# A change to a kernel

A Trainium2 kernel in Tile. Each change is traced through the code before it is run; then its result is given, and at the end why.

## The inputs

From the reference program:

~~~python
D_MODEL = 1024
BATCH = 1
SEQ = 256
DEPTH = 1
D_MIX = 512
N_BRANCH = 3
GLA_HEADS = 4
GLA_DK = 64
GLA_DV = 128
GLA_RANK = 16
GLA_TAU = 16.0
GLA_CHUNK = 64
POOL_WINDOWS = (2, 4, 8, 16)
POOL_GROUPS = 4
POOL_GC = D_MIX // POOL_GROUPS
MOBA_HEADS = 8
MOBA_DH = D_MIX // MOBA_HEADS
MOBA_BLOCK = 256
MOBA_TOPK = 3
MOBA_QBLOCK = 128
D_FF = -(-8 * D_MODEL // (3 * 256)) * 256
EPS = 1e-6
NEG = -1e30
IN_SIZES = (GLA_HEADS * GLA_DK, GLA_HEADS * GLA_DK, GLA_HEADS * GLA_DV, GLA_RANK,
            GLA_HEADS * GLA_DV, D_MIX, D_MIX, D_MIX, D_MIX, N_BRANCH * D_MODEL)
D_IN = sum(IN_SIZES)
CHUNK = 64
NEG_BIG = -1e30
HG_HEADS = 8
HG_DK = 128
HG_DV = 128
HG_QK = HG_HEADS * HG_DK
HG_W = HG_HEADS * HG_DV
ML_HEADS = 4
ML_DQK = 128
ML_DV = 256
ML_CONV = 4
ML_QK = ML_HEADS * ML_DQK
ML_W = ML_HEADS * ML_DV
MB_HEADS = 16
MB_P = 64
MB_GROUPS = 4
MB_N = 128
MB_CONV = 4
MB_W = MB_HEADS * MB_P
MB_CONV_DIM = MB_W + 2 * MB_GROUPS * MB_N
D_FF_2 = 2816
FFN_CONV = 3
def setup_inputs(seed=0):
    out = dict(first_inputs(seed))
    for name, value in second_inputs(seed + 1).items():
        if name != "x":
            out[name + "_2"] = value
    return out
def setup_inputs(seed=0):
    import zlib
    import numpy as np
    out = dict(_drawn_inputs(seed))
    spreads = {}
    factors = {'hg_norm_g_2': 7.161,
     'ml_conv_b_2': 8.0,
     'ml_norm_g_2': 7.109,
     'mb_conv_b_2': 6.664,
     'mb_d_2': 4.949,
     'mb_norm_g_2': 3.735,
     'ffn_conv_b_2': 6.475,
     'norm2_g_2': 5.228}
    for name, (base, spread) in spreads.items():
        noise = np.random.default_rng([zlib.crc32(name.encode()), seed]).standard_normal(out[name].shape)
        drawn = base * np.exp(spread * noise) if base else spread * noise
        out[name] = jnp.asarray(drawn.astype(out[name].dtype))
    for name, factor in factors.items():
        out[name] = (out[name] * factor).astype(out[name].dtype)
    return out
~~~

## The kernel

This version passes the check below. Parts that the changes do not touch are left out, as marked.

~~~python
from contextlib import ExitStack
import numpy as np
import concourse.bass as bass
import concourse.tile as tile
from concourse import mybir
F32 = mybir.dt.float32
F32R = mybir.dt.float32r
U32 = mybir.dt.uint32
I32 = mybir.dt.int32
AF = mybir.ActivationFunctionType
ALU = mybir.AluOpType
AX = mybir.AxisListType
T = 256
D = 1024
KT = 8
DFF = 2816
FT = DFF // 128
EPS = 1e-6
NEG = -1e30
LV = (1, 2, 4, 8, 16)
KB = {8: 6, 16: 8, 256: 3, 384: 4, 512: 3}
WBUF = dict(wr=2, wh=3, wl=3)
NBIG = 10
BW = 2112
PP = 4
MOBA_H = 8
NPOW = 1
CUTS = lambda n: (4, 4)
NFIRST = 3
N2 = 3
FIRSTCUT = {2: 4, 3: 2}
WARM = 42
AH0 = 4
FN = 0
MID = [("mv", 0), ("qk", 0), ("mv", 1), ("qk", 1), ("mv", 2), ("qk", 2), ("mv", 3), ("qk", 3), ("mo", 0), ("mo", 1), ("mo", 2), ("mo", 3), ("xbc", 0), ("xbc", 1), ("xbc", 2), ("xbc", 3), ("xbc", 4), ("z", 0), ("xbc", 5), ("z", 1), ("xbc", 6), ("z", 2), ("xbc", 7), ("z", 3)]
MID_ML = ("xbc", 0)
# ... lines 37 to 66 left out
CONST, CONST_OFF, ALIBI = _const_arrays()
def _vec_list(i):
    f = np.float32
    def ch(a):
        a = np.asarray(a).reshape(-1)
        return a.reshape(-1, 128).T
    def taps(a):
        a = np.asarray(a)
        a = a.reshape(a.shape[-2], -1, 128)
        return a.transpose(2, 1, 0).reshape(128, -1)
# ... lines 77 to 99 left out
VEC_W = dict(gla_b_g=2, gla_norm=1,
# ... lines 101 to 103 left out
VEC_OFF = {}
# ... lines 105 to 108 left out
VEC_N = _at
# ... lines 110 to 112 left out
PW = 2144
WW = 2176
PIECES = []
PIECE_AT = {}
def _add(key, mat, k0, nk, c0, nc):
    PIECE_AT[key] = len(PIECES)
    PIECES.append((mat, k0, nk, c0, nc))
def _plan():
    def src(blk, name):
        return ("w_in", IN1[name]) if blk == "1" else ("w_in_2", IN2[name])
    def cm(blk, name, js):
        mat, c0 = src(blk, name)
        for j in js:
            _add((blk + name, j), mat, 0, 8, c0 + 256 * j, 256)
    def tm(blk, name, js):
        mat, c0 = src(blk, name)
        for j in js:
            _add((blk + name, j), mat, 4 * (j % 2), 4, c0 + 512 * (j // 2), 512)
    def tail(blk, wo, fg, fu, up0, wd):
        for j in range(4):
            _add((blk + "wo", j), wo, 4 * (j % 2), 4, 512 * (j // 2), 512)
        for j in range(11):
            _add((blk + "fg", j), fg, 0, 8, 256 * j, 256)
            _add((blk + "fu", j), fu, 0, 8, up0 + 256 * j, 256)
        for j in range(2):
            for s in range(6):
                _add((blk + "wd", j, s), wd, 4 * s, min(4, FT - 4 * s), 512 * j, 512)
# ... lines 140 to 167 left out
BIG = {PIECE_AT[k] for b in "12" for k in ((b + "wo", 3), (b + "fg", 0), (b + "fu", 0))} | {PIECE_AT["2hi", 0]}
# ... lines 169 to 175 left out
    for n, (mat, k0, nk, c0, nc) in enumerate(PIECES):
# ... lines 177 to 195 left out
class Prog:
    def __init__(self, ctx, tc, A):
        self.tc, self.nc, self.A = tc, tc.nc, A
        e = ctx.enter_context
        self.cp = e(tc.tile_pool(name="cp", bufs=1))
        self.wp = e(tc.tile_pool(name="wp", bufs=3))
        e(tc.tile_pool(name="pd", bufs=1)).tile([128, 48], F32, name="padw")
        self.big = e(tc.tile_pool(name="big", bufs=NBIG))
        self.hp = e(tc.tile_pool(name="hp", bufs=1))
        self.wk = e(tc.tile_pool(name="wk", bufs=2))
        self.pp = e(tc.tile_pool(name="pp", bufs=PP, space=bass.MemoryType.PSUM))
        self.dp = e(tc.tile_pool(name="dp", bufs=1, space=bass.MemoryType.DRAM))
        self.mx = e(tc.tile_pool(name="mx", bufs=8 - PP, space=bass.MemoryType.PSUM))
# ... lines 209 to 214 left out
    def urgent(self, f, *a):
        with self.tc.high_priority():
            return f(*a)
    def name(self, s="t"):
        self.n += 1
        return f"{s}{self.n}"
    def b8(self, dt=F32, w=2048):
        return self.big.tile([128, BW], dt, tag="b8", name=self.name("b"))[:, :w]
    def w1(self, w=256):
        return self.wk.tile([128, w], F32, tag=f"k{w}", name=self.name("k"), bufs=KB[w])
    def hold(self):
        return self.wk.tile([128, 512], F32, tag="hold", name=self.name("hold"), bufs=2)
    def ps(self):
        return self.mx.tile([128, 512], F32, tag="mx", name=self.name("m"))
    def pps(self):
        return self.pp.tile([128, 512], F32, tag="pp", name=self.name("pp"))
    def v(self, name, j=0, n=1):
        o, w = VEC_OFF[name]
        return self.vec[:, o + j:o + j + n]
    def c(self, name):
        o, w = CONST_OFF[name]
        return self.const[:, o:o + w]
    def act(self, out, in_, func=AF.Copy, **k):
        return self.nc.scalar.activation(out=out, in_=in_, func=func, **k)
    def tt(self, out, a, b, op):
        return self.nc.vector.tensor_tensor(out=out, in0=a, in1=b, op=op)
    def stt(self, out, a, s, b, op0, op1):
        return self.nc.vector.scalar_tensor_tensor(out=out, in0=a, scalar=s, in1=b, op0=op0, op1=op1)
    def ts(self, out, a, s1, s2, op0, op1=None):
        if op1 is None:
            return self.nc.vector.tensor_scalar(out, a, s1, None, op0=op0)
        return self.nc.vector.tensor_scalar(out, a, s1, s2, op0=op0, op1=op1)
    def mm(self, out, lhsT, rhs, start=True, stop=True):
        return self.nc.tensor.matmul(out, lhsT=lhsT, rhs=rhs, start=start, stop=stop)
    def split(self, src, hi, lo, scale=None):
        self.act(hi, src, AF.Copy, scale=1.0 if scale is None else scale)
        if scale is None:
            self.tt(lo, src, hi.bitcast(F32), ALU.subtract)
        else:
            self.stt(lo, src, scale, hi.bitcast(F32), ALU.mult, ALU.subtract)
    def tick(self):
        for f in self.pend:
            f()
        self.pend = []
        for g in list(self.bg):
            if next(g, self) is self:
                self.bg.remove(g)
    def drain(self, gens=None):
        for g in list(self.bg) if gens is None else gens:
            for _ in g:
                pass
            if g in self.bg:
                self.bg.remove(g)
    def start(self, *gens):
        def run():
            for g in gens:
                yield from g
        g = run()
        self.bg.append(g)
        return g
    def setup(self):
        nc, A = self.nc, self.A
        self.x = self.cp.tile([128, 2, D], F32, name="x")
        self.const = self.cp.tile([128, CONST.shape[1]], F32, name="const")
        self.vec = self.cp.tile([128, VEC_N], F32, name="vecs")
        self.wg2 = self.cp.tile([16, 256], F32, name="wg2")
        self.mhalf = self.cp.tile([128, 16], F32, name="mhalf")
        self.warm = self.wk.tile([128, 1024], mybir.dt.bfloat16, tag="junk", name="warm", bufs=1)[:, :128]
        self.nc.vector.memset(self.warm, 0.0)
        self.nc.vector.memset(self.mhalf, -0.5)
        self.ones = self.cp.tile([128, 128], F32, name="ones")
        self.nc.vector.memset(self.ones, 1.0)
        self.sg = self.cp.tile([128, 16], F32, name="sgain")
        self.ident = self.c("ident")
        self.cp.tile([128, 16], F32, name="pad")
    def load_first(self):
        nc, A = self.nc, self.A
        xg = self.b8(w=KT + KT * T)
        self.pre, self.xt = xg[:, :KT], xg[:, KT:].rearrange("p (k t) -> p k t", k=KT)
        xt = self.xt
        xh, xl = self.r8()
        bufs = [self.buffers(0), self.buffers(1)]
        cols = [slice(512 * k, 512 * k + 512) for k in range(4)]
        def load_w(k, q):
            q.dma_start(out=bufs[k // 4][0][:, cols[k % 4]], in_=A["w"][k // 4, :, cols[k % 4]])
        for k in range(KT):
            s = slice(KT + T * k if k else 0, KT + T * k + T)
            nc.sync.dma_start(out=xg[:, s], in_=A["xt"][:, s])
            load_w(k, nc.sync if k > 1 else nc.scalar)
        self.act(self.sg[:, 12:13], self.mhalf[:, 0:1], AF.Square)
        ps = self.ps()
        for _ in range(WARM):
            self.mm(ps[:, :128], self.warm, self.warm)
        self.fetched = 2
        y = [self.pps() for _ in range(2)]
        for k in range(KT):
            raw, hi, lo = bufs[k // 4]
            c = cols[k % 4]
            g = self.pre[:, k:k + 1]
            if k:
                self.act(xh[:, k], xt[:, k], scale=g)
            else:
                self.ts(xh[:, k], xt[:, k], g, None, ALU.mult)
            self.act(hi[:, c], raw[:, c])
            self.stt(xl[:, k], xt[:, k], g, xh[:, k].bitcast(F32), ALU.mult, ALU.subtract)
            self.tt(lo[:, c], raw[:, c], hi[:, c].bitcast(F32), ALU.subtract)
            for i, (a, w) in enumerate(((xh, hi), (xl, hi), (xh, lo))):
                for t in range(2):
                    self.mm(y[t], a[:, k, 128 * t:128 * t + 128], w[:, c], start=k == 0 and i == 0,
                            stop=k == KT - 1 and i == 2)
        self.fetch(4)
        for t in range(2):
            nc.sync.dma_start(out=self.x[:, t], in_=A["x"][128 * t:128 * t + 128])
        nc.sync.dma_start(out=self.const, in_=A["const"])
        self.fetch(5)
        nc.sync.dma_start(out=self.vec, in_=A["vec"])
        nc.sync.dma_start(out=self.wg2, in_=A["wg2"])
        return xh, xl, y
    def load_consts(self):
        self.ts(self.sg[:, 0:1], self.v("gla_norm"), 0.5, None, ALU.mult)
        self.ts(self.sg[:, 1:2], self.v("hg_norm"), 0.5, None, ALU.mult)
        self.ts(self.sg[:, 2:4], self.v("ml_norm", 0, 2), 0.5, None, ALU.mult)
        self.ts(self.sg[:, 4:12], self.v("mb_norm", 0, 8), 0.25, None, ALU.mult)
    def load_gains(self, j, n):
        g = self.b8(w=n * D)
        self.nc.gpsimd.dma_start(out=g, in_=self.A["gains"][:, D * j:D * (j + n)].to_broadcast([128, n * D]))
        return [g[:, D * i:D * i + D] for i in range(n)]
    def buffers(self, n):
        raw = self.wp.tile([128, PW], F32, tag="wr", name=f"wr{n}", bufs=WBUF["wr"])
        if n in BIG:
            return raw, self.b8(F32R), self.b8(F32R)
        return (raw, *(self.wp.tile([128, WW], F32R, tag=g, name=f"{g}{n}", bufs=WBUF[g]) for g in ("wh", "wl")))
    def fetch(self, upto):
        while self.fetched < min(upto, len(PIECES)):
            n = self.fetched
            mat, k0, nk, c0, ncol = PIECES[n]
            w = nk * ncol
            raw, hi, lo = self.buffers(n)
            cut = lambda m: [(w * i // m, w * (i + 1) // m) for i in range(m)]
            for a, b in cut(FIRSTCUT.get(n, 1)):
                self.nc.sync.dma_start(out=raw[:, a:b], in_=self.A["w"][n, :, a:b])
            hc, lc = CUTS(n)
            for a, b in cut(hc):
                self.act(hi[:, a:b], raw[:, a:b])
            for a, b in cut(lc):
                self.tt(lo[:, a:b], raw[:, a:b], hi[:, a:b].bitcast(F32), ALU.subtract)
            self.split_w[n] = tuple(t[:, :w].rearrange("p (k c) -> p k c", k=nk) for t in (hi, lo))
            self.fetched += 1
    def piece(self, key, ahead=2):
        n = PIECE_AT[key]
        self.fetch(n + 1 + ahead)
        return self.split_w.pop(n)
    def three(self, out, pairs, start=True, stop=True, low=0):
        n = len(pairs)
        k = 0
        for i in (0, 1, 2) if low == 0 else (0, 2, 1):
            for (ah, al), (bh, bl) in pairs:
                a, b = ((ah, bh), (ah, bl), (al, bh))[i]
                self.mm(out, a, b, start=start and k == 0, stop=stop and k == 3 * n - 1)
                k += 1
    def mm_tm(self, out, X, t, w, k0=0, start=True, stop=True):
        s = slice(128 * t, 128 * t + 128)
        self.three(out, [((X[0][:, k0 + k, s], X[1][:, k0 + k, s]), (w[0][:, k], w[1][:, k]))
                         for k in range(w[0].shape[1])], start, stop, 1)
    def proj_cm(self, key, X, done):
        wh, wl = self.piece(key)
        nk, ncol = wh.shape[1], wh.shape[2]
        xh, xl = X
        for c0 in range(0, ncol // 128, 2):
            ps = self.pps().rearrange("p (c t) -> p c t", c=2)
            for c in range(2):
                s = slice(128 * (c0 + c), 128 * (c0 + c + 1))
                self.three(ps[:, c], [((wh[:, k, s], wl[:, k, s]), (xh[:, k], xl[:, k])) for k in range(nk)])
            done(ps, c0)
        self.tick()
    def proj_tm(self, name, j, X, done):
        if j % 2 == 0:
            self.open[name] = [self.pps() for _ in range(2)]
        w = self.piece((name, j))
        for t in range(2):
            self.mm_tm(self.open[name][t], X, t, w, 4 * (j % 2), j % 2 == 0, j % 2 == 1)
        if j % 2:
            done(self.open.pop(name), slice(256 * j - 256, 256 * j + 256))
        self.tick()
    def proj_tm_all(self, key, X, done):
        w = self.piece(key)
        n = w[0].shape[2]
        ps = [self.pps()[:, :n] for _ in range(2)]
        for t in range(2):
            self.mm_tm(ps[t], X, t, w)
        done(ps)
        self.tick()
    def rsq(self, src, mul, total=False):
        n = src.shape[1]
        if total:
            s = self.w1(16)
# ... lines 411 to 425 left out
    def square_sum(self, src, out):
        w = src.shape[1]
        junk = self.wk.tile([128, 512], F32, tag="junk", name=self.name("junk"), bufs=1)
        self.nc.scalar.activation(out=junk[:, :w], in_=src, func=AF.Square, accum_out=out)
    def to_km(self, src, gain, t, hi, lo, scale=None):
        n = src.shape[1] // 128
        one = gain.shape[1] == 1
        s = slice(128 * t, 128 * t + 128)
        parts = []
        for q in range(0, n, 4):
            part = src[:, 128 * q:128 * q + 512]
            if scale is not None:
                hn = self.w1(512)
                if q:
                    self.act(hn, part, scale=scale)
                else:
                    self.ts(hn, part, scale, None, ALU.mult)
                part = hn
            parts.append(part)
        def stage():
            banks = []
            for part in parts:
                ps = self.ps().rearrange("p (k t) -> p k t", k=4)
                for k in range(4):
                    self.nc.tensor.transpose(ps[:, k], part[:, 128 * k:128 * k + 128], self.ident)
                banks.append(ps)
            for b, ps in enumerate(banks):
                q = 4 * b
                if one:
                    self.split(ps, hi[:, q:q + 4, s], lo[:, q:q + 4, s], scale=gain)
                else:
                    for k in range(4):
                        self.split(ps[:, k], hi[:, q + k, s], lo[:, q + k, s], scale=gain[:, q + k:q + k + 1])
        return stage
    def mean_square(self, src, out):
        junk = self.wk.tile([128, 512], F32, tag="junk", name=self.name("junk"), bufs=1)
        self.nc.scalar.activation(out=junk[:, :src.shape[1]], in_=src, func=AF.Square, scale=D ** -0.5, accum_out=out)
    def power(self, a):
        r = self.w1(16)[:, :1]
        self.nc.gpsimd.tensor_tensor(out=r, in0=a, in1=self.mhalf[:, :1], op=ALU.pow)
        return r
    def x_rstd(self, t):
        ss = self.w1(8)
        for q in range(2):
            self.mean_square(self.x[:, t, 512 * q:512 * q + 512], ss[:, q:q + 1])
        self.ts(ss[:, 2:3], ss[:, 1:2], ss[:, 0:1], EPS, ALU.add, ALU.add)
        return self.power(ss[:, 2:3])
    def first_h(self, r, rb, h):
        yield
        ps = self.ps()
        for t in range(2):
            d = self.w1()
            self.ts(d[:, :128], self.ident, r[t], None, ALU.mult)
            self.mm(ps[:, 128 * t:128 * t + 128], self.ones, d[:, :128])
        self.act(rb, ps[:, :T])
        for k in range(0, KT, 2):
            x = self.xt[:, k:k + 2]
            self.tt(x, x, rb[:, None, :].to_broadcast([128, 2, T]), ALU.mult)
            for i in (k, k + 1):
                self.split(self.xt[:, i], h[0][:, i], h[1][:, i], scale=self.pre[:, i:i + 1])
            yield
    def post_norm(self, t, yg, a):
        r = self.power(a)
        for q in range(2):
            s = slice(512 * q, 512 * q + 512)
            self.stt(self.x[:, t, s], yg[:, s], r, self.x[:, t, s], ALU.mult, ALU.add)
    def pre_half(self, t, q, buf, gain, ss):
        s = slice(512 * q, 512 * q + 512)
        self.mean_square(self.x[:, t, s], ss[:, q:q + 1])
        self.tt(buf[:, s], self.x[:, t, s], gain[:, s], ALU.mult)
    def pre_norm(self, t, buf, ss, h):
        self.ts(ss[:, 2:3], ss[:, 1:2], ss[:, 0:1], EPS, ALU.add, ALU.add)
        r = self.power(ss[:, 2:3])
        self.ts(buf[:, 0:512], buf[:, 0:512], r, None, ALU.mult)
        self.act(buf[:, 512:1024], buf[:, 512:1024], scale=r)
        s = slice(128 * t, 128 * t + 128)
        def stage():
            for q in (0, 4):
                ps = self.ps().rearrange("p (k t) -> p k t", k=4)
                for k in range(4):
                    self.nc.tensor.transpose(ps[:, k], buf[:, 128 * (q + k):128 * (q + k) + 128], self.ident)
                self.split(ps, h[0][:, q:q + 4, s], h[1][:, q:q + 4, s])
        return stage
    def new_h(self):
        def one(nm):
            t = self.hp.tile([128, 2048], F32R, tag=nm, name=self.name(nm), bufs=1)
            return t.rearrange("p (k t) -> p k t", k=KT)
        return one("hhi"), one("hlo")
    def new_at(self, n):
        at = []
        for _ in range(n):
            a = self.b8()[:, :1536].rearrange("p (h c) -> p h c", h=4)
            self.nc.gpsimd.memset(a, 0.0)
            at.append(a)
        return at
    def r8(self, n=8):
        if n == 4:
            a = self.b8(F32R).rearrange("p (s k t) -> p s k t", s=2, k=4)
            return a[:, 0], a[:, 1]
        return tuple(self.b8(F32R).rearrange("p (k t) -> p k t", k=n) for _ in range(2))
    def decay_levels(self, order, where, per, Q, K, Fd, at, tots):
        nc = self.nc
        nh = len(order)
        lv = self.c("lvl").rearrange("p (l c) -> p l c", l=6)
        av = self.hold()[:, :64 * nh].rearrange("p (g c) -> p g c", c=32)
        fl = lambda a: a.rearrange("p c t -> p (c t)")
        def banks(n, width, body):
            for s0 in range(0, nh, n):
                pv = self.ps()[:, :2 * n * width].rearrange("p (g c) -> p g c", c=width)
                for i in range(n):
                    body(pv, i, *where(order[s0 + i]))
                yield s0, pv
        def small(q):
            def body(pv, i, p, c):
                for t in range(2):
                    for j in range(4):
                        s = slice(128 * t + 32 * j, 128 * t + 32 * j + 32)
                        self.mm(pv[32 * j:32 * j + 32, 2 * i + t], K[p, c, s], q[p, c, s])
            return banks(per, 32, body)
# ... lines 545 to 558 left out
                def body(pv, i, p, c):
                    for t in range(2):
                        for b in range(2):
                            s = 128 * t + 64 * b
                            self.mm(pv[64 * b:64 * b + 32, 2 * i + t], K[p, c, s:s + 32], Q[p, c, s + 32:s + 64])
# ... lines 564 to 567 left out
                def body(pv, i, p, c):
                    for t in range(2):
                        s = 128 * t
                        self.mm(pv[0:64, 2 * i + t], K[p, c, s:s + 64], Q[p, c, s + 64:s + 128])
# ... lines 572 to 575 left out
                def body(pv, i, p, c):
                    self.mm(wide(pv)[:, i], K[p, c, 0:128], Q[p, c, 128:256])
# ... lines 578 to 595 left out
    def place(self, at, s0, p0, np_, c0, src):
        k, n = src.shape[1] // 2, src.shape[2]
        d = at[s0 // 4][p0:p0 + np_, s0 % 4:s0 % 4 + k].rearrange("p h (b c) -> p h b c", b=3)
        self.act(d[:, :, 0:3:2, c0:c0 + n], src.rearrange("p (h b) c -> p h b c", b=2))
# ... lines 600 to 627 left out
    def silu2(self, out, src):
        w = 1
        for n in src.shape[1:]:
            w *= n
        th = self.w1(512 if w > 256 else 256)[:, :w]
        t3 = th if len(src.shape) == 2 else th.rearrange("p (a b) -> p a b", a=src.shape[1])
        self.act(t3, src, AF.Tanh, scale=0.5)
        self.stt(out, t3, 1.0, src, ALU.add, ALU.mult)
    def silu_tm(self, dst):
        def done(ps, c):
            for t in range(2):
                self.silu2(dst[:, t, c], ps[t])
        return done
# ... lines 641 to 670 left out
        def turn(c):
            turned[c] = []
            for s in prob.pop(c):
                tp = self.ps()
                for j in range(3):
                    nc.tensor.transpose(tp[:, 128 * j:128 * j + 128], s[:, 128 * j:128 * j + 128], self.ident)
                pt = self.w1(384)
                self.act(pt, tp[:, :384])
                turned[c].append(pt)
        def values(c):
            pts = turned.pop(c)
            po = self.ps()
            for t, o, ts in ((0, slice(0, 256), slice(0, 256)), (1, slice(128, 256), slice(256, 384))):
                for i, p in enumerate(rows):
                    h = 2 * c + i
                    self.mm(po[p, o], v[:, t, 64 * h:64 * h + 64], pts[i][:, ts], start=t == 0, stop=t == 1)
            self.split(po[:, :T], OH[:, c], OL[:, c])
# ... lines 688 to 702 left out
        src, lag = u, 1
# ... lines 704 to 724 left out
        ps = self.ps()
# ... lines 726 to 736 left out
    def gates(self, b, gkey, h):
        G = self.b8().rearrange("p (k t) -> p k t", k=8)
        for j in range(4):
            self.proj_cm((gkey, 4 * b + j), h,
                         lambda ps, c0, j=j: self.act(G[:, 2 * j:2 * j + 2], ps, AF.Tanh, scale=0.5))
        return G
    def branch(self, G, nm, Y, mixed=None):
        first = self.mix is None
        if first:
            self.mix = self.b8().rearrange("p (k t) -> p k t", k=8)
        per = 4 if Y[0].shape[1] == 4 else 2
        def done(ps, c0, j):
            n = per * j + c0
            acc = self.mix[:, n:n + 2]
            if first:
                self.stt(acc, G[:, n:n + 2], 1.0, ps, ALU.add, ALU.mult)
            else:
                t3 = self.w1(512).rearrange("p (a b) -> p a b", a=2)
                self.stt(t3, G[:, n:n + 2], 1.0, ps, ALU.add, ALU.mult)
                self.tt(acc, acc, t3, ALU.add)
            if mixed:
                self.split(acc, mixed[0][:, n:n + 2], mixed[1][:, n:n + 2], scale=0.5)
        for j in range(8 // per):
            self.proj_cm((nm, j), Y, lambda ps, c0, j=j: done(ps, c0, j))
    def out_tiles(self, key, M, half, chain):
        w, y = {}, {}
        def go(j, t):
            q, last = j // 2, j % 2 == 1
            if j not in w:
                w[j] = self.piece((key, j), ahead=AH0 if j == 0 else 0)
            if not last:
                y[t, q] = self.pps()
            self.mm_tm(y[t, q], M, t, w[j], 4 * last, not last, last)
            if last:
                half(t, q, y[t, q])
        for j in range(4):
            go(j, 0)
        stage = self.urgent(chain, 0)
        self.fetch(self.fetched + FN)
        for j in range(4):
            if j == 3:
                stage()
            go(j, 1)
        return lambda: self.urgent(chain, 1)
    def down_tiles(self, key, f, half, chain):
        for j in range(2):
            w, stage = {}, None
            y = [self.pps() for _ in range(2)]
            todo = [(s, t) for s in range(6 if j == 0 else 3) for t in range(2)]
            if j:
                todo += [(s, t) for t in range(2) for s in range(3, 6)]
            for s, t in todo:
                if stage and s == 5:
                    stage()
                k0 = 4 * s
                if s not in w:
                    w[s] = self.piece((key, j, s), ahead=2 if j == 0 or s < 3 else 5 - s)
                nk = w[s][0].shape[1]
                self.three(y[t], [((f[k0 + k][0][:, 128 * t:128 * t + 128], f[k0 + k][1][:, 128 * t:128 * t + 128]),
                                   (w[s][0][:, k], w[s][1][:, k])) for k in range(nk)], s == 0, s == 5, 1)
                if s == 5:
                    half(t, j, y[t])
                    if j and t == 0:
                        stage = self.urgent(chain, 0)
                        self.fetch(self.fetched + 1)
        return lambda: self.urgent(chain, 1)
    def first_tm(self, keys, h, psum, done, rest):
        w = {}
        for t in range(2):
            for i, k in enumerate(keys):
                if t == 0:
                    w[k] = self.piece(k, ahead=0)
                ps, k0 = psum(k, t)
                self.mm_tm(ps, h, t, w[k], k0, k0 == 0, k0 + w[k][0].shape[1] == KT)
                for f in self.pend:
                    f()
                s = done(k, t, ps)
                self.pend = [s] if s else []
                if t == 0 and i == 0:
                    stage = rest()
            if t == 0:
                stage()
    def turn(self, store, k, t, ps):
        s = self.w1()
        self.act(s, ps)
        def stage():
            if t == 0:
                store[k] = self.ps().rearrange("p (c t) -> p c t", c=2)
            for c in range(2):
                self.nc.tensor.transpose(store[k][:, c, 128 * t:128 * t + 128], s[:, 128 * c:128 * c + 128],
                                         self.ident)
        return stage
    def ffn(self, blk, h, gate, up, rest):
        f, st, got = [], {}, {}
        keys = [(blk + "fg", 0), (blk + "fu", 0), (blk + "fg", 1), (blk + "fu", 1)][:NFIRST]
        ps = {}
        def psum(k, t):
            if t == 0:
                ps[k] = self.pps()
            return ps[k][:, T * t:T * t + T], 0
        self.first_tm(keys, h, psum, lambda k, t, ps: self.turn(st, k, t, ps), rest)
        def pair(j):
            t = self.w1(512)
            self.tt(t.rearrange("p (a b) -> p a b", a=2), got.pop(("fg", j)), got.pop(("fu", j)), ALU.mult)
            if len(f) % 8 == 0:
                self.fcur = (self.b8(F32R), self.b8(F32R))
            o = 256 * (len(f) % 8)
            hi, lo = self.fcur[0][:, o:o + 512], self.fcur[1][:, o:o + 512]
            self.split(t, hi, lo)
            for c in range(2):
                f.append((hi[:, 256 * c:256 * c + 256], lo[:, 256 * c:256 * c + 256]))
        def late():
            for n, k in enumerate(keys):
                kind, j = k[0][1:], k[1]
                got[kind, j] = (gate, up)[n % 2](st[k], j)
                if n % 2:
                    pair(j)
# ... lines 854 to 858 left out
                def done(ps, c0):
                    self.tick()
                    got[kind, j] = ev(ps, j)
# ... lines 862 to 865 left out
    def block1(self, xg):
# ... lines 867 to 871 left out
        r = [self.cp.tile([128, 1], F32, name=f"r0_{t}") for t in range(2)]
        def ev_v(dst):
            def done(ps, c):
                for t in range(2):
                    self.act(dst[:, t, c], ps[t], scale=r[t])
            return done
# ... lines 878 to 886 left out
        def ev_mq(ps, j):
            for c in range(2):
                self.stt(mq[:, 2 * j + c], ps[:, c], self.const[:, o + 2 * j + c:o + 2 * j + c + 1], rb, ALU.mult, ALU.mult)
# ... lines 890 to 905 left out
        gt = self.wk.tile([128, 2, 16], F32, tag="g1", name="g1", bufs=1)
        def ev_gr(ps, j):
            for t in range(2):
                if j:
                    self.act(gt[:, t], ps[t][:, 248:264])
                    self.silu2(gr[:, t, 264:512], ps[t][:, :248])
                else:
                    self.silu2(gr[:, t, 0:264], ps[t])
        self.proj_tm_all(("1gr", 1), h, lambda ps: ev_gr(ps, 1))
        gd = self.start(self.gla_decay(gt, Fd))
        self.proj_tm_all(("1gr", 0), h, lambda ps: ev_gr(ps, 0))
        self.proj_cm(("1gq", 0), h, lambda ps, c0: self.act(GQ, ps, scale=0.125))
        self.proj_cm(("1gk", 0), h, lambda ps, c0: self.act(GK, ps))
        self.drain([gd])
        wh = lambda hh: (slice(64 * (hh % 2), 64 * (hh % 2) + 64), hh // 2)
        order = (0, 2, 1, 3)
        gla = self.start(
# ... lines 923 to 927 left out
        G = self.gates(2, "1gt", h)
# ... lines 929 to 932 left out
        G = self.gates(1, "1gt", h)
        self.drain([pool])
        self.branch(G, "1brb", yb)
        G = self.gates(0, "1gt", h)
# ... lines 937 to 939 left out
        post, pre = self.load_gains(0, 2)
        h = self.new_h()
        buf = self.b8().rearrange("p (t c) -> p t c", t=2)
        ss = [[self.w1(8) for _ in range(2)] for _ in range(2)]
        def half(t, q, y):
            s = slice(512 * q, 512 * q + 512)
            self.mean_square(y, ss[t][0][:, q:q + 1])
            self.tt(buf[:, t, s], y, post[:, s], ALU.mult)
        def chain(t):
            a = ss[t][0]
            self.ts(a[:, 2:3], a[:, 1:2], a[:, 0:1], EPS, ALU.add, ALU.add)
            self.post_norm(t, buf[:, t], a[:, 2:3])
            for q in range(2):
                self.pre_half(t, q, buf[:, t], pre, ss[t][1])
            return self.pre_norm(t, buf[:, t], ss[t][1], h)
        def gate(ps, j):
            s3 = self.w1(512).rearrange("p (a b) -> p a b", a=2)
            self.act(s3, ps, AF.Silu)
            return s3
        rest = self.out_tiles("1wo", mixed, half, chain)
        f = self.ffn("1", h, gate, lambda ps, j: ps, rest)
        post1, pre1 = self.load_gains(2, 2)
        h = self.new_h()
        buf1 = self.b8().rearrange("p (t c) -> p t c", t=2)
        ss1 = [[self.w1(8) for _ in range(2)] for _ in range(2)]
        def half1(t, q, y):
            s = slice(512 * q, 512 * q + 512)
            self.mean_square(y, ss1[t][0][:, q:q + 1])
            self.tt(buf1[:, t, s], y, post1[:, s], ALU.mult)
        def chain(t):
            a = ss1[t][0]
            self.ts(a[:, 2:3], a[:, 1:2], a[:, 0:1], EPS, ALU.add, ALU.add)
            self.post_norm(t, buf1[:, t], a[:, 2:3])
            for q in range(2):
                self.pre_half(t, q, buf1[:, t], pre1, ss1[t][1])
            return self.pre_norm(t, buf1[:, t], ss1[t][1], h)
        return h, self.down_tiles("1wd", f, half1, chain)
    def conv(self, out, ps, wname, bname, ch, taps):
        w = lambda k: self.v(wname, taps * ch + k)
        self.act(out, ps, AF.Identity, scale=w(taps - 1), bias=self.v(bname, ch))
        for d in range(1, taps):
            self.stt(out[:, d:], ps[:, :T - d], w(taps - 1 - d), out[:, d:], ALU.mult, ALU.add)
    def conv_silu(self, out, ps, wname, bname, ch0, taps):
        u3 = self.w1(512).rearrange("p (a b) -> p a b", a=2)
        for c in range(2):
            self.conv(u3[:, c], ps[:, c], wname, bname, ch0 + c, taps)
        self.silu2(out, u3)
    def lb_consts(self):
        lbt = self.wk.tile([128, 6, 8], F32, tag="lb", name="lbt", bufs=1)
# ... lines 989 to 999 left out
    def rows(self, rt):
        nc = self.nc
        ps = self.ps()[:, :T]
# ... lines 1003 to 1006 left out
        self.act(x, ps, AF.Identity, bias=self.v("rows", 0))
# ... lines 1008 to 1010 left out
        R = self.wk.tile([128, T], F32, tag="rowR", name="rowR", bufs=1)
        nc.vector.memset(R, 0.0)
        one = self.ones[0:16, 0:1].to_broadcast([16, T])
        row = lambda n: self.wk.tile([n, T], F32, tag="rowt", name=self.name("rowt"), bufs=3)
# ... lines 1015 to 1025 left out
        al = self.wk.tile([16, 2], F32, tag="rowa", name="rowa", bufs=1)
# ... lines 1027 to 1036 left out
        cols = self.wk.tile([128, 2, 128], F32, tag="rowc", name="rowc", bufs=1)
# ... lines 1038 to 1041 left out
        em = self.wk.tile([128, 8], F32, tag="rowe", name="rowe", bufs=1)
# ... lines 1043 to 1045 left out
    def store_rows(self, name, src):
        d = self.dp.tile([src.shape[0], T + 128], F32, name=name)
        self.nc.gpsimd.dma_start(out=d[:, 0:T], in_=src)
        self.nc.gpsimd.dma_start(out=d[:, T:], in_=src[:, 128:T])
        return d
    def row_bc(self, d, j):
        w = self.w1(384)
        self.nc.gpsimd.dma_start(out=w, in_=d[j:j + 1, :].to_broadcast([128, T + 128]))
        return w
    def causal_w(self, w, col):
        msk = self.c("cmask")
        for i, (a, b) in enumerate(((0, 256), (256, 384))):
            self.stt(w[:, a:b], w[:, a:b], self.rcols[:, i, col:col + 1], msk[:, a:b], ALU.add, ALU.min)
        self.act(w, w, AF.Exp)
        return w
    def mlstm(self, q, k, v, SO, Y):
        nc = self.nc
        dn = self.wk.tile([128, 5, 8], F32, tag="mdn", name="mdn", bufs=1)
        prob = {}
        bc = {h: self.row_bc(self.row_ml, h) for h in range(2)}
        def scores(h):
            w = self.causal_w(bc.pop(h), h)
            st = self.ps()
            self.mm(st[:, 0:256], k[:, h, 0:128], q[:, h, 0:256])
            self.mm(st[:, 256:384], k[:, h, 128:256], q[:, h, 128:256])
            self.stt(w, st[:, :384], 0.25 * 128 ** -0.5, w, ALU.mult, ALU.mult)
            prob[h] = w
# ... lines 1073 to 1111 left out
    def ssd(self, xs, Bm, Cm, SZ, Y):
# ... lines 1113 to 1128 left out
        ss = self.wk.tile([128, 8], F32, tag="sss", name="sss", bufs=1)
        cb, ms, py = {}, {}, {}
        def weights(h):
            g = h // 4
            if h % 4 == 0:
                cb[g] = self.ps()
                self.mm(cb[g][:, 0:256], Bm[:, g, 0:128], Cm[:, g, 0:256])
                self.mm(cb[g][:, 256:384], Bm[:, g, 128:256], Cm[:, g, 128:256])
            w = self.causal_w(bc.pop(h), 64 + h)
            self.stt(w, w, 0.25, cb[g][:, :384], ALU.mult, ALU.mult)
            ms[h] = w
# ... lines 1140 to 1175 left out
    def block2(self, h, rest):
# ... lines 1177 to 1179 left out
        self.ml_gain = self.cp.tile([128, 8], F32, name="mlg")
        self.ts(self.ml_gain.rearrange("p (h e) -> p h e", e=2), self.v("ml_norm", 0, 2)[:, None, :].to_broadcast([128, 4, 2]),
                0.5, None, ALU.mult)
        V = tm(self.b8())
        keys = [("2hi", j) for j in range(N2)]
        V_ps = {}
        def psum(k, t):
            j = k[1]
            if j % 2 == 0:
                V_ps[j // 2, t] = self.pps()
            return V_ps[j // 2, t], 4 * (j % 2)
        def ev_i(k, t, ps):
            if k[1] % 2:
                self.act(V[:, t, 256 * k[1] - 256:256 * k[1] + 256], ps)
# ... lines 1194 to 1198 left out
        def ev_f(ps, c0, j):
            th = self.w1(512)
            self.act(th.rearrange("p (a b) -> p a b", a=2), ps, AF.Tanh, scale=0.5)
            for c in range(2):
                n = 2 * j + c
                lb = lambda i: self.lb[:, i, n:n + 1]
                a = th[:, T * c:T * c + T]
                self.ts(Fd[:, n], a, lb(1), lb(2), ALU.mult, ALU.add)
                self.ts(K[:, n], a, lb(4), lb(3), ALU.mult, ALU.add)
# ... lines 1208 to 1211 left out
        SG = tm(self.b8())
# ... lines 1213 to 1218 left out
        rt = self.wk.tile([128, 2, 128], F32, tag="rowc", name="rowg", bufs=1)
        self.nc.gpsimd.memset(rt, 0.0)
        def ev_hg(ps, j):
            for t in range(2):
                if j:
                    for o, c, n in ((0, 244, 4), (32, 248, 4), (64, 252, 16)):
                        self.act(rt[:, t, o:o + n], ps[t][:, c:c + n])
                    self.silu2(SG[:, t, 780:1024], ps[t][:, :244])
                else:
                    self.silu2(SG[:, t, 512:780], ps[t])
# ... lines 1229 to 1231 left out
        MV = self.b8(w=2056).rearrange("p (t h c) -> p t h c", t=2, h=4)
        self.nc.gpsimd.memset(MV[:, :, :, 256:257], 1.0)
        SO = tm(self.b8())
        qk = eight(self.b8())
        xs, bcm, SZ, mlstm = [], [], [], None
# ... lines 1237 to 1261 left out
        xs, bcm, SZ = xs[0], bcm[0], SZ[0]
# ... lines 1263 to 1265 left out
        G = self.gates(0, "2gt", h)
        self.branch(G, "2brh", yh)
        G = self.gates(1, "2gt", h)
        self.branch(G, "2brm", ym)
        G = self.gates(2, "2gt", h)
# ... lines 1271 to 1274 left out
        h = self.new_h()
        buf = self.b8().rearrange("p (t c) -> p t c", t=2)
        ss = [self.w1(8) for _ in range(2)]
        def half(t, q, y):
            xs = self.x[:, t, 512 * q:512 * q + 512]
            self.tt(xs, xs, y, ALU.add)
            self.pre_half(t, q, buf[:, t], pre, ss[t])
        rest = self.out_tiles("2wo", mixed, half, lambda t: self.pre_norm(t, buf[:, t], ss[t], h))
        def ev(ps, n0):
            s3 = self.w1(512).rearrange("p (a b) -> p a b", a=2)
            for c in range(2):
                self.conv(s3[:, c], ps[:, c], "ffn_conv_w", "ffn_conv_b", n0 + c, 3)
            return s3
        def gate(ps, j):
            s3 = ev(ps, 2 * j)
            self.act(s3, s3, AF.Silu)
            return s3
        f = self.ffn("2", h, gate, lambda ps, j: ev(ps, FT + 2 * j), rest)
        return f
    def final(self, f, out):
        g, = self.load_gains(5, 1)
        buf = self.b8().rearrange("p (t c) -> p t c", t=2)
        ss = [self.w1(8) for _ in range(2)]
        def half(t, q, ps):
            s = slice(512 * q, 512 * q + 512)
            xs = self.x[:, t, s]
            self.tt(xs, xs, ps, ALU.add)
            self.pre_half(t, q, buf[:, t], g, ss[t])
        def chain(t):
            a, s = ss[t], slice(128 * t, 128 * t + 128)
            self.ts(a[:, 2:3], a[:, 1:2], a[:, 0:1], EPS, ALU.add, ALU.add)
            r = self.power(a[:, 2:3])
            self.ts(buf[:, t, 0:512], buf[:, t, 0:512], r, None, ALU.mult)
            self.act(buf[:, t, 512:1024], buf[:, t, 512:1024], scale=r)
            self.nc.sync.dma_start(out=out[s, 0:512], in_=buf[:, t, 0:512])
            self.nc.scalar.dma_start(out=out[s, 512:1024], in_=buf[:, t, 512:1024])
            return lambda: None
        self.down_tiles("2wd", f, half, chain)()
    def run(self, out):
        self.setup()
        xg = self.load_first()
        h, rest = self.block1(xg)
        f = self.block2(h, rest)
        self.final(f, out)
def kernel(**inputs):
    import concourse.bacc as bacc
    from concourse.bass_utils import run_bass_kernel_spmd
    arrays = pack(inputs)
    nc = bacc.Bacc("TRN2", target_bir_lowering=False, num_devices=1)
    aps = {k: nc.dram_tensor(k, a.shape, mybir.dt.from_np(a.dtype), kind="ExternalInput").ap()
           for k, a in arrays.items()}
    out = nc.dram_tensor("out", (T, D), F32, kind="ExternalOutput").ap()
    with tile.TileContext(nc) as tc, ExitStack() as ctx:
        Prog(ctx, tc, aps).run(out)
    r = run_bass_kernel_spmd(nc, [arrays], core_ids=[0])
    return r.results[0]["out"].reshape(1, T, D)
~~~

## The check

Each version is built for the chip and then run in the instruction-level simulator with its race detector on. The run must end, and the outputs must be finite and agree with the reference within bounds. A version can fail by a data race, a semaphore race, a deadlock, NaN or inf, wrong values, a read of memory that it has not written, or a refusal by the build. The simulator fills memory that was never written with NaN and refuses most reads of bytes that still belong to an earlier tile. Tile gives a tile its slot at its first write; tiles of one tag take their slots in the order in which the code first writes them, while other ready work may be reordered; a deadlock over slots is found when the kernel is built.

## Change 1, to the kernel above

~~~diff
--- before.py
+++ after.py
@@ -364,18 +364,20 @@
         n = PIECE_AT[key]
         self.fetch(n + 1 + ahead)
         return self.split_w.pop(n)
-    def three(self, out, pairs, start=True, stop=True, low=0):
+    def three(self, out, pairs, start=True, stop=True, low=0, between=None):
         n = len(pairs)
         k = 0
-        for i in (0, 1, 2) if low == 0 else (0, 2, 1):
+        for n3, i in enumerate((0, 1, 2) if low == 0 else (0, 2, 1)):
+            if n3 == 2 and between:
+                between()
             for (ah, al), (bh, bl) in pairs:
                 a, b = ((ah, bh), (ah, bl), (al, bh))[i]
                 self.mm(out, a, b, start=start and k == 0, stop=stop and k == 3 * n - 1)
                 k += 1
-    def mm_tm(self, out, X, t, w, k0=0, start=True, stop=True):
+    def mm_tm(self, out, X, t, w, k0=0, start=True, stop=True, between=None):
         s = slice(128 * t, 128 * t + 128)
         self.three(out, [((X[0][:, k0 + k, s], X[1][:, k0 + k, s]), (w[0][:, k], w[1][:, k]))
-                         for k in range(w[0].shape[1])], start, stop, 1)
+                         for k in range(w[0].shape[1])], start, stop, 1, between)
     def proj_cm(self, key, X, done):
         wh, wl = self.piece(key)
         nk, ncol = wh.shape[1], wh.shape[2]
@@ -460,16 +462,19 @@
     def mean_square(self, src, out):
         junk = self.wk.tile([128, 512], F32, tag="junk", name=self.name("junk"), bufs=1)
         self.nc.scalar.activation(out=junk[:, :src.shape[1]], in_=src, func=AF.Square, scale=D ** -0.5, accum_out=out)
-    def power(self, a):
+    def part(self, src, ss, q):
+        self.mean_square(src, ss[:, q:q + 1])
+        if q == 0:
+            self.ts(ss[:, 2:3], ss[:, 0:1], EPS, None, ALU.add)
+    def power(self, ss, last=1):
         r = self.w1(16)[:, :1]
-        self.nc.gpsimd.tensor_tensor(out=r, in0=a, in1=self.mhalf[:, :1], op=ALU.pow)
+        self.nc.gpsimd.tensor_scalar(r, ss[:, last:last + 1], ss[:, 2:3], -0.5, op0=ALU.add, op1=ALU.pow)
         return r
     def x_rstd(self, t):
         ss = self.w1(8)
         for q in range(2):
-            self.mean_square(self.x[:, t, 512 * q:512 * q + 512], ss[:, q:q + 1])
-        self.ts(ss[:, 2:3], ss[:, 1:2], ss[:, 0:1], EPS, ALU.add, ALU.add)
-        return self.power(ss[:, 2:3])
+            self.part(self.x[:, t, 512 * q:512 * q + 512], ss, q)
+        return self.power(ss)
     def first_h(self, r, rb, h):
         yield
         ps = self.ps()
@@ -484,18 +489,17 @@
             for i in (k, k + 1):
                 self.split(self.xt[:, i], h[0][:, i], h[1][:, i], scale=self.pre[:, i:i + 1])
             yield
-    def post_norm(self, t, yg, a):
-        r = self.power(a)
+    def post_norm(self, t, yg, ss):
+        r = self.power(ss)
         for q in range(2):
             s = slice(512 * q, 512 * q + 512)
             self.stt(self.x[:, t, s], yg[:, s], r, self.x[:, t, s], ALU.mult, ALU.add)
     def pre_half(self, t, q, buf, gain, ss):
         s = slice(512 * q, 512 * q + 512)
-        self.mean_square(self.x[:, t, s], ss[:, q:q + 1])
+        self.part(self.x[:, t, s], ss, q)
         self.tt(buf[:, s], self.x[:, t, s], gain[:, s], ALU.mult)
     def pre_norm(self, t, buf, ss, h):
-        self.ts(ss[:, 2:3], ss[:, 1:2], ss[:, 0:1], EPS, ALU.add, ALU.add)
-        r = self.power(ss[:, 2:3])
+        r = self.power(ss)
         self.ts(buf[:, 0:512], buf[:, 0:512], r, None, ALU.mult)
         self.act(buf[:, 512:1024], buf[:, 512:1024], scale=r)
         s = slice(128 * t, 128 * t + 128)
@@ -778,22 +782,35 @@
                 stage()
             go(j, 1)
         return lambda: self.urgent(chain, 1)
-    def down_tiles(self, key, f, half, chain):
+    def down_tiles(self, key, f, half, chain, narrow=False):
         for j in range(2):
             w, stage = {}, None
             y = [self.pps() for _ in range(2)]
             todo = [(s, t) for s in range(6 if j == 0 else 3) for t in range(2)]
             if j:
                 todo += [(s, t) for t in range(2) for s in range(3, 6)]
+            def go(s, t, ks, cs=slice(0, 512)):
+                x = lambda k, i: f[4 * s + k][i][:, 128 * t:128 * t + 128]
+                self.three(y[t][:, cs], [((x(k, 0), x(k, 1)), (w[s][0][:, k, cs], w[s][1][:, k, cs])) for k in ks],
+                           s == 0, s == 5 and ks[-1] == 1, 1)
             for s, t in todo:
-                if stage and s == 5:
-                    stage()
-                k0 = 4 * s
                 if s not in w:
                     w[s] = self.piece((key, j, s), ahead=2 if j == 0 or s < 3 else 5 - s)
-                nk = w[s][0].shape[1]
-                self.three(y[t], [((f[k0 + k][0][:, 128 * t:128 * t + 128], f[k0 + k][1][:, 128 * t:128 * t + 128]),
-                                   (w[s][0][:, k], w[s][1][:, k])) for k in range(nk)], s == 0, s == 5, 1)
+                ks = range(w[s][0].shape[1])
+                if narrow and j and t and s >= 3:
+                    if s == 5:
+                        for c in (0, 256):
+                            cs = slice(c, c + 256)
+                            for i in range(3, 6):
+                                go(i, t, range(w[i][0].shape[1]), cs)
+                            half(t, j, y[t][:, cs], c)
+                    continue
+                if stage and s == 5:
+                    go(s, t, ks[:1])
+                    stage()
+                    go(s, t, ks[1:])
+                else:
+                    go(s, t, ks)
                 if s == 5:
                     half(t, j, y[t])
                     if j and t == 0:
@@ -807,15 +824,14 @@
                 if t == 0:
                     w[k] = self.piece(k, ahead=0)
                 ps, k0 = psum(k, t)
-                self.mm_tm(ps, h, t, w[k], k0, k0 == 0, k0 + w[k][0].shape[1] == KT)
+                self.mm_tm(ps, h, t, w[k], k0, k0 == 0, k0 + w[k][0].shape[1] == KT,
+                           stage if t == 0 and i == len(keys) - 1 else None)
                 for f in self.pend:
                     f()
                 s = done(k, t, ps)
                 self.pend = [s] if s else []
                 if t == 0 and i == 0:
                     stage = rest()
-            if t == 0:
-                stage()
     def turn(self, store, k, t, ps):
         s = self.w1()
         self.act(s, ps)
@@ -943,12 +959,10 @@
         ss = [[self.w1(8) for _ in range(2)] for _ in range(2)]
         def half(t, q, y):
             s = slice(512 * q, 512 * q + 512)
-            self.mean_square(y, ss[t][0][:, q:q + 1])
+            self.part(y, ss[t][0], q)
             self.tt(buf[:, t, s], y, post[:, s], ALU.mult)
         def chain(t):
-            a = ss[t][0]
-            self.ts(a[:, 2:3], a[:, 1:2], a[:, 0:1], EPS, ALU.add, ALU.add)
-            self.post_norm(t, buf[:, t], a[:, 2:3])
+            self.post_norm(t, buf[:, t], ss[t][0])
             for q in range(2):
                 self.pre_half(t, q, buf[:, t], pre, ss[t][1])
             return self.pre_norm(t, buf[:, t], ss[t][1], h)
@@ -964,12 +978,10 @@
         ss1 = [[self.w1(8) for _ in range(2)] for _ in range(2)]
         def half1(t, q, y):
             s = slice(512 * q, 512 * q + 512)
-            self.mean_square(y, ss1[t][0][:, q:q + 1])
+            self.part(y, ss1[t][0], q)
             self.tt(buf1[:, t, s], y, post1[:, s], ALU.mult)
         def chain(t):
-            a = ss1[t][0]
-            self.ts(a[:, 2:3], a[:, 1:2], a[:, 0:1], EPS, ALU.add, ALU.add)
-            self.post_norm(t, buf1[:, t], a[:, 2:3])
+            self.post_norm(t, buf1[:, t], ss1[t][0])
             for q in range(2):
                 self.pre_half(t, q, buf1[:, t], pre1, ss1[t][1])
             return self.pre_norm(t, buf1[:, t], ss1[t][1], h)
@@ -1295,21 +1307,24 @@
         g, = self.load_gains(5, 1)
         buf = self.b8().rearrange("p (t c) -> p t c", t=2)
         ss = [self.w1(8) for _ in range(2)]
-        def half(t, q, ps):
-            s = slice(512 * q, 512 * q + 512)
+        def half(t, q, ps, c=0):
+            a, w = ss[t], ps.shape[1]
+            s = slice(512 * q + c, 512 * q + c + w)
             xs = self.x[:, t, s]
             self.tt(xs, xs, ps, ALU.add)
-            self.pre_half(t, q, buf[:, t], g, ss[t])
+            self.part(xs, a, 3 if c else q)
+            if w < 512 and not c:
+                self.tt(a[:, 2:3], a[:, 2:3], a[:, 1:2], ALU.add)
+            self.tt(buf[:, t, s], xs, g[:, s], ALU.mult)
         def chain(t):
-            a, s = ss[t], slice(128 * t, 128 * t + 128)
-            self.ts(a[:, 2:3], a[:, 1:2], a[:, 0:1], EPS, ALU.add, ALU.add)
-            r = self.power(a[:, 2:3])
-            self.ts(buf[:, t, 0:512], buf[:, t, 0:512], r, None, ALU.mult)
-            self.act(buf[:, t, 512:1024], buf[:, t, 512:1024], scale=r)
-            self.nc.sync.dma_start(out=out[s, 0:512], in_=buf[:, t, 0:512])
-            self.nc.scalar.dma_start(out=out[s, 512:1024], in_=buf[:, t, 512:1024])
+            s, m = slice(128 * t, 128 * t + 128), 608
+            r = self.power(ss[t], 3 if t else 1)
+            self.act(buf[:, t, m:], buf[:, t, m:], scale=r)
+            self.ts(buf[:, t, :m], buf[:, t, :m], r, None, ALU.mult)
+            self.nc.sync.dma_start(out=out[s, :m], in_=buf[:, t, :m])
+            self.nc.scalar.dma_start(out=out[s, m:], in_=buf[:, t, m:])
             return lambda: None
-        self.down_tiles("2wd", f, half, chain)()
+        self.down_tiles("2wd", f, half, chain, True)()
     def run(self, out):
         self.setup()
         xg = self.load_first()
~~~

### Trace

1. The diff, hunk by hunk:
   - `three` and `mm_tm` gain `between`, called before the third pass.
   - `part` fills an `ss` column (tag k8) and, for `q == 0`, column 2. `power` becomes one GpSimd `tensor_scalar`. `x_rstd`, `post_norm`, `pre_half` and `pre_norm` follow.
   - `down_tiles` gains `go`, a cut of piece 5 around `stage()`, and a `narrow` path that writes 256-column halves of a `pp` bank.
   - `first_tm` moves `stage()` into the last key's t=0 product, which touches tag mx and `h` columns 128:256.
   - Both `half`/`chain` pairs of block1 use `part` and the new `post_norm`.
   - `final` gets `half(..., c=0)`, `ss` column 3, and a split of the output at m = 608.

2. `three` with `low=1` runs passes 0, 2, 1. `n3` counts 0, 1, 2, so `between` runs once, before pass `(ah, bl)`. `k` still climbs from 0 to 3n-1, so `start=start and k == 0` and `stop=stop and k == 3 * n - 1` fall on the same matmuls as before. Calls that pass no `between` are unchanged.

3. `first_tm`: is `stage` bound when it is used? `keys` has NFIRST = 3 or N2 = 3 entries. The conditional reads `stage` only at t=0, i=2, and it is bound at i=0 by `stage = rest()`. At t=1 the condition is false. The old call after the t=0 loop is gone, so the stage still runs exactly once.

4. Does the moved stage overwrite operands of the open product? `pre_norm` for t=1 uses `s = slice(128, 256)` and writes `h[0][:, q:q + 4, s]`. The open product is `mm_tm(ps, h, 0, ...)`, which reads columns 0:128. The columns are disjoint, and the t=1 products that read 128:256 are traced later. This closes on the slices.

5. Do the transposes disturb the open accumulation? The open group sits in a `pp` bank. The transposes write tiles from `self.ps()`, in the `mx` pool, so they are in other banks. The Trainium skill's PSUM page says that a first-matmul flag clears bits only in the bank written, times the quadrants written. The open group's bits survive.

6. mx slots in ffn, with 8 - PP = 4 banks. By hand: at i=1 the pending turn of key 0 takes one. At i=2 the stage takes two, then the pending turn of key 1 takes the fourth. Key 2's turn at t=1, i=0 needs a fifth tile. Its slot comes from a stage bank, freed by `self.split(ps, ...)`, which waits only for transposes and `h`. The old order was key 0, key 1, stage, stage, key 2, with the same peak. No cycle forms: `chain(1)` was traced at i=0 and needs nothing from the last key's third pass. For "2hi" the printed part of `ev_i` takes no mx tile.

7. `part` and `power`: who writes column 2? At `q == 0`, `self.ts(ss[:, 2:3], ss[:, 0:1], EPS, None, ALU.add)` follows the accumulator write of column 0. Every user goes q=0 before q=1: `x_rstd` by its range, `out_tiles` through `q = j // 2`, `down_tiles` through j, and the chains through `for q in range(2)`. `power` then gives (ss1 + (ss0 + EPS))^-0.5, which is the old value apart from rounding.

8. Is the new GpSimd instruction legal? `tensor_scalar(r, ss[:, last:last + 1], ss[:, 2:3], -0.5, op0=ALU.add, op1=ALU.pow)` has an SBUF output, one SBUF tensor, one fp32 `[128, 1]` pointer scalar and one immediate. No PSUM operand appears, so the GpSimd ban on PSUM is not met. `pow` already ran on this engine as a `tensor_tensor`. The argument order matches that of `ts`. The Trainium skill does not list the operations of a GpSimd `tensor_scalar`, so a small builder risk stays open.

9. Old callers of `power(a)`: a `[128, 1]` argument would now index columns past its width. All printed callers pass the whole `ss`. Parts of block1 and the tails of rsq, mlstm and ssd are left out and are not guessed at. In block1 both `post_norm` calls pass `ss[t][0]` or `ss1[t][0]`, which are 8 wide.

10. Slots of k8 (6) and k16 (8): `part` adds no tile, and first writes stay in the old order: `ss[t][0]` in `half`, `ss[t][1]` in `chain`. The junk tile has one slot and keeps one taker per mean square; `final` adds one more taker. Its 256-wide write into `junk[:, :256]` is read by nobody.

11. `down_tiles` without narrow. With s=0, `go` gets ks = range(4), start is True, and stop is False because s is not 5. With s=3, both flags are False. Piece 5 has min(4, 22 - 20) = 2 k values, so `ks[-1] == 1` and stop is True. At j=1, t=1, s=5 the stage exists: `go(5, 1, range(0, 1))` has ks[-1] = 0 and stop False, then `stage()`, then range(1, 2) with stop True. The indices are f[20] and f[21], the last of the 22. Each (s, k, t) product occurs once. The stage writes the new `h`, not f.

12. `down_tiles` with narrow, j=1, t=1. For s=0, 1, 2 the full 512 columns are accumulated, with start at s=0. At s=3 and s=4 `continue` skips the products. At s=5, with c=0, `go(3)`, `go(4)` and `go(5)` run on columns 0:256, then `half(1, 1, y[1][:, 0:256], 0)`. With c=256 the same runs on 256:512. All of w[3], w[4] and w[5] were taken at t=0 in this j and stay in `w`. Does the second half overwrite instead of adding? No start flag is raised in either half, and the s=0 matmul set the bits of all 512 columns, so both halves add.

13. A bank conflict on y[1]: VectorE reads columns 0:256 in `self.tt(xs, xs, ps, ALU.add)` while TensorE is to write 256:512 of the same bank. The Trainium skill's PSUM page makes that a collision even for disjoint columns if the two run at once. Both accesses are to one tile, and Tile serializes any pair of two engines on the same bank of one tensor. The c=256 matmuls therefore wait for the read, and the read waits for the c=0 matmuls. The cost is time only. `mean_square` reads `xs` in SBUF.

14. Does weight supply block the narrow path? wh and wl have 3 slots each, and the old t=1 loop also held pieces 3 to 5. `ahead=5 - s` asks for nothing beyond piece 5. No later piece is needed before the release.

15. Sums in `final`, t=1: q=0 gives ss0 and ss2 = ss0 + EPS. The c=0 half has w = 256, so column 1 gets its squares, and `self.tt(a[:, 2:3], a[:, 2:3], a[:, 1:2], ALU.add)` adds them. The c=256 half writes column 3. `power(ss[1], 3)` yields (ss3 + ss0 + EPS + ss1)^-0.5, with every column counted once. For t=0, w is 512, the addition is skipped, and `power(ss[0], 1)` is right. Column 3 is read only for t=1, after its write.

16. Slices in `final`: for c=256, s = 768:1024, matching xs, g and buf. The scaling covers 608: on ScalarE and :608 on VectorE, 1024 columns in all, and both DMAs use the same cut. Each DMA reads what one engine wrote, an ordering Tile derives from the buf tile. Chain 1 comes from the returned lambda, after both halves.

17. Weighing: flags, slots, bank order and sums all close. The riskiest new access is the second-half accumulation into y[1] beside VectorE's read of its first half. It is closed by Tile's same-bank ordering and by the absence of a start flag in `go` for s≥3. What remains is the builder's acceptance of the GpSimd `tensor_scalar` with `pow`, plus a caller of `power` in unseen lines. The forecast is that the version passes.

Verdict before the run: it passes the check (chance of passing: 88 in 100).

### Result

The version was refused by the build.

~~~text
AssertionError: tensor_scalar on nc.gpsimd: op0=add and op1=pow must each be one of bypass, add, subtract, mult, max, min, is_equal, is_gt, is_ge, is_le, is_lt, the Pool engine's TENSOR_SCALAR op set (neuron-cc: NCC_IXCG966 "Instruction engine check failed (Pool)"; a bit-vector op pair is a Vector-engine-only form there, NCC_IBIR766). not_equal and the bit-vector ops run on nc.vector.tensor_scalar; divide, pow, mod and abs_max on neither engine's tensor_scalar
  line 1331, in run: h, rest = self.block1(xg)
  line 896, in block1: self.ts(r[t], self.x_rstd(t), 1.0, None, ALU.mult)
  line 477, in x_rstd: return self.power(ss)
  line 471, in power: self.nc.gpsimd.tensor_scalar(r, ss[:, last:last + 1], ss[:, 2:3], -0.5, op0=ALU.add, op1=ALU.pow)
~~~

## Trying a fix

The message refuses op1=pow in a tensor_scalar on nc.gpsimd; op0=add is in its list. The line is the change's new one in `power`, reached from `run` through `block1`, `x_rstd(t)` and `self.power(ss)`. Step 8 took `pow` as proven because it ran here as `tensor_tensor`, but the set that the message lists is that of TENSOR_SCALAR, and it adds that `pow` runs on neither engine's tensor_scalar, so a move to `self.ts` fails too. A repair can form `ss[:, last:last + 1] + ss[:, 2:3]` and then raise it with the old `tensor_tensor` and `self.mhalf`. Doing both inside `power` serves every caller and keeps the EPS column and column 3. No other printed line passes `pow` to a tensor_scalar.

~~~diff
--- before.py
+++ after.py
@@ -469,5 +469,6 @@
     def power(self, ss, last=1):
         r = self.w1(16)[:, :1]
-        self.nc.gpsimd.tensor_scalar(r, ss[:, last:last + 1], ss[:, 2:3], -0.5, op0=ALU.add, op1=ALU.pow)
+        self.ts(r, ss[:, last:last + 1], ss[:, 2:3], None, ALU.add)
+        self.nc.gpsimd.tensor_tensor(out=r, in0=r, in1=self.mhalf[:, :1], op=ALU.pow)
         return r
     def x_rstd(self, t):
~~~

Both instruction forms already build in the passing kernel: a one-op `self.ts` with a pointer scalar, and the GpSimd `tensor_tensor` with `pow`. The tile `r` is still one k16 tile, now first written by VectorE and then raised in place, element by element, with Tile ordering the two writes. No slot is added. The first refusal may hide a fault in the moved stages, the `narrow` path or a left-out caller of `power`; those traces close, so passing is likely. Chance of passing: 88 in 100.

The patched version stopped with an error in the simulator.

~~~text
RuntimeError: I-12141: start=False matmul into pp694_11944 outside an open accumulation group in that PSUM bank (none started, already stopped, or the data belongs to another group): missing start=True?
~~~

### A second try, on top of the first

The first fault is gone: the build went through, and the simulator now shows one it hid. I-12141 is a start=False matmul into the pp tile pp694_11944 with no open group. That is likely `y[1]` at j=1 of the `narrow` path, the only printed place where this follows a stop. Matmul s=0 opens one group over 512 columns. At c=0, `go(5, ...)` has `ks[-1] == 1`, so stop falls on columns 0:256 and closes the group; c=256 then begins with `go(3, ...)`, start False. Step 12 followed the written bits alone. Each half can have its own group, open from s=0 to its own stop. A bank of its own for 256:512 gives that, whereas one late stop would have VectorE read an open group.

~~~diff
--- before.py
+++ after.py
@@ -788,4 +788,5 @@
             w, stage = {}, None
             y = [self.pps() for _ in range(2)]
+            right = self.pps() if narrow and j else None
             todo = [(s, t) for s in range(6 if j == 0 else 3) for t in range(2)]
             if j:
@@ -793,5 +794,6 @@
             def go(s, t, ks, cs=slice(0, 512)):
                 x = lambda k, i: f[4 * s + k][i][:, 128 * t:128 * t + 128]
-                self.three(y[t][:, cs], [((x(k, 0), x(k, 1)), (w[s][0][:, k, cs], w[s][1][:, k, cs])) for k in ks],
+                out = right if cs.start else y[t]
+                self.three(out[:, cs], [((x(k, 0), x(k, 1)), (w[s][0][:, k, cs], w[s][1][:, k, cs])) for k in ks],
                            s == 0, s == 5 and ks[-1] == 1, 1)
             for s, t in todo:
@@ -799,11 +801,14 @@
                     w[s] = self.piece((key, j, s), ahead=2 if j == 0 or s < 3 else 5 - s)
                 ks = range(w[s][0].shape[1])
-                if narrow and j and t and s >= 3:
-                    if s == 5:
+                if narrow and j and t:
+                    if s < 3:
+                        for c in (0, 256):
+                            go(s, t, ks, slice(c, c + 256))
+                    elif s == 5:
                         for c in (0, 256):
                             cs = slice(c, c + 256)
                             for i in range(3, 6):
                                 go(i, t, range(w[i][0].shape[1]), cs)
-                            half(t, j, y[t][:, cs], c)
+                            half(t, j, (right if c else y[t])[:, cs], c)
                     continue
                 if stage and s == 5:
~~~

Each half now starts at s=0 and stops at s=5 in its own bank, with every product once, so neither stop touches the other group. At j=1 three `pp` tiles are live out of PP = 4; the third can take the slot of the first j=0 tile, whose `half` is traced earlier, so no cycle over slots forms. The weights stay the same tiles. The rest of `final`, with column 3 and m = 608, has not yet been compared, a small risk. Chance of passing: 90 in 100.

The patched version passed the check.

The pass confirms that both faults the messages named are cured, though the patched version was not run on a chip. The patch gives up the fused sum and power, one of the two `pp` banks that j=1 of `final` left spare, and the 512-wide t=1 products for s < 3. Keeping `y[1]` with one stop after c=256 was not tried. The first try says step 8 "took `pow` as proven"; that step left "a small builder risk" open.

## Why change 1 failed

For the first fault the deciding rule is the build's: each of the two operations of a GpSimd `tensor_scalar` has to be in that form's own set. Before the change, `power` used the `tensor_tensor` form, so its `pow` did not come under this rule.

The second fault has its own rule, from the simulator: a matmul issued as in this kernel without the start flag is accepted only while its accumulation group is open, and a stop closes it. The old code put the stop of each `y[t]` on its last matmul, with `s == 5` passed once for each tile. The `narrow` path raises the stop twice for `y[1]` at j=1, once per column half, and only s=0 starts a group. The Trainium skill's PSUM page says that a last-matmul flag behaves like no flag and leaves the written bits set, so by the bits the c=256 products would add. So the repair satisfies the check's group rule and does not mend a sum that this stop would spoil on a chip: each half has its own start, stop and bank.

On a chip. The build refuses this version, so no program exists and nothing reaches a chip.

The trace in hindsight. Step 8 went wrong. It checked memory, dtype, scalar shape and argument order, then argued that "`pow` already ran on this engine as a `tensor_tensor`". That carried an operation from one instruction form to another. It named the builder risk, yet step 17 gave it little weight.

The printed code gave a reason for doubt. The `power` of the kernel before the change gives `pow` its exponent as a tensor operand, `self.mhalf[:, :1]`, from a tile filled with -0.5. A scalar immediate would have made that operand needless if the form were allowed. This is a hint and no proof.

Step 12 went wrong as well. It followed the start flags and the written bits and left out the stop that `go(5)` raises at the end of c=0, although step 11 had worked out where `ks[-1] == 1` raises it. Step 17 repeated the closing by the absence of a start flag, and the first try's forecast leaned on it.

The arithmetic in steps 7 and 15 recounts correctly: each square sum and `EPS` enters once. The patched version gives the two halves separate banks, so its pass does not test the shared bank of steps 12 and 13.

To carry over. When a change fuses two operations into a GpSimd `tensor_scalar`, check each of `op0` and `op1` against the set allowed for that instruction form on that engine. An operation accepted in `tensor_tensor` there, as `pow` was, shows nothing about `tensor_scalar`. When a change cuts one accumulation into column halves, follow the stop flag as well as the start flag: under the check's group rule a matmul of the second half issued as in this kernel without the start flag needs a group that is still open, so there it must not follow the stop of its group.
